# A change to a kernel

A Trainium2 kernel in raw Bass for eight cores. Each change is traced through the code before it is run; then its result is given, and at the end why.

## The inputs

From the reference program:

~~~python
D_MODEL = 1024
BATCH = 32
SEQ = 2048
DEPTH = 1
HEAD_DIM = 64
N_HEADS = D_MODEL // HEAD_DIM
NSA_HEADS = N_HEADS // 2
SB_HEADS = N_HEADS - NSA_HEADS
NSA_KV_GROUPS = 2
NSA_REP = NSA_HEADS // NSA_KV_GROUPS
CMP_BLOCK = 32
CMP_STRIDE = 16
CMP_HIDDEN = 256
SEL_BLOCK = 64
SEL_TOP = 8
SEL_QBLK = 32
WINDOW = 512
QBLK = 128
N_BUCKETS = 32
MAX_DISTANCE = 128
D_FF = 2816
CONV_WIDTH = 3
EPS = 1e-6
NEG_INF = -1e30
FORCED_BONUS = 1e6
NSA_WIDTH = NSA_HEADS * HEAD_DIM
SB_WIDTH = SB_HEADS * HEAD_DIM
KV_WIDTH = NSA_KV_GROUPS * HEAD_DIM
GATE_WIDTH = NSA_HEADS * 3
IN_SPLIT_SIZES = (NSA_WIDTH, KV_WIDTH, KV_WIDTH, KV_WIDTH, KV_WIDTH, KV_WIDTH, KV_WIDTH,
                  GATE_WIDTH, SB_WIDTH, SB_WIDTH, SB_WIDTH)
IN_COLS = sum(IN_SPLIT_SIZES)
def setup_inputs(seed: int = 0) -> dict:
    key = jax.random.key(seed)
    ks = jax.random.split(key, 24)
    f32 = jnp.float32
    L = DEPTH
    def normal(k, shape, scale):
        return jax.random.normal(k, shape, f32) * scale
    def gain(k, shape):
        return 1.0 + 0.02 * jax.random.normal(k, shape, f32)
    return {
        'x': normal(ks[0], (BATCH, SEQ, D_MODEL), 1.0),
        'norm1_w': gain(ks[1], (L, D_MODEL)),
        'w_in': normal(ks[2], (L, D_MODEL, IN_COLS), D_MODEL ** -0.5),
        'cmp_pos_k': normal(ks[3], (L, CMP_BLOCK, HEAD_DIM), 0.1),
        'cmp_pos_v': normal(ks[4], (L, CMP_BLOCK, HEAD_DIM), 0.1),
        'cmp_k_w1': normal(ks[5], (L, CMP_BLOCK * HEAD_DIM, CMP_HIDDEN), (CMP_BLOCK * HEAD_DIM) ** -0.5),
        'cmp_k_w2': normal(ks[6], (L, CMP_HIDDEN, HEAD_DIM), CMP_HIDDEN ** -0.5),
        'cmp_v_w1': normal(ks[7], (L, CMP_BLOCK * HEAD_DIM, CMP_HIDDEN), (CMP_BLOCK * HEAD_DIM) ** -0.5),
        'cmp_v_w2': normal(ks[8], (L, CMP_HIDDEN, HEAD_DIM), CMP_HIDDEN ** -0.5),
        'gate_b': normal(ks[9], (L, GATE_WIDTH), 0.01),
        'nsa_out_norm_w': gain(ks[10], (L, NSA_WIDTH)),
        'sb_out_norm_w': gain(ks[11], (L, SB_WIDTH)),
        'w_out': normal(ks[12], (L, D_MODEL, D_MODEL), D_MODEL ** -0.5),
        'norm2_w': gain(ks[13], (L, D_MODEL)),
        'w_up': normal(ks[14], (L, D_MODEL, 2 * D_FF), D_MODEL ** -0.5),
        'conv_w': normal(ks[15], (L, CONV_WIDTH, 2 * D_FF), CONV_WIDTH ** -0.5),
        'conv_b': normal(ks[16], (L, 2 * D_FF), 0.01),
        'w_down': normal(ks[17], (L, D_FF, D_MODEL), D_FF ** -0.5),
        'rel_bias': normal(ks[18], (N_BUCKETS, NSA_HEADS), 0.1),
        'final_norm_w': gain(ks[19], (D_MODEL,)),
    }
~~~

## The kernel

This version passes the check below. Parts that the changes do not touch are left out, as marked.

~~~python
import numpy as np
from contextlib import ExitStack
import concourse.bass as bass
import concourse.mybir as mybir
from concourse.bass_utils import run_bass_kernel_spmd
F32 = mybir.dt.float32
BF16 = mybir.dt.bfloat16
AF = mybir.ActivationFunctionType
ALU = mybir.AluOpType
AX = mybir.AxisListType
T = 2048
D = 1024
DFF = 2816
NCORE = 8
NEG = -30000.0
EPS = 1e-6
ENGS = ['pe', 'act', 'dve', 'pool', 'sp']
CH = 4096
NWS = 5
class Task:
    def __init__(self, eng, prio, grp, cost, r, w, ops):
        self.eng, self.prio, self.grp, self.cost, self.r, self.w, self.ops = eng, prio, grp, cost, r, w, ops
        self.nbytes = 0
def _hpush(h, x):
    h.append(x)
    i = len(h) - 1
    while i > 0:
        p = (i - 1) // 2
        if h[p] <= h[i]:
            break
        h[p], h[i] = h[i], h[p]
        i = p
# ... lines 33 to 130 left out
class Sched:
    def __init__(self):
        self.prog = {e: [] for e in ENGS}
        self.cnt = {e: 0 for e in ENGS}
        self.seen = {e: {} for e in ENGS}
        self.lastw = {}
        self.readers = {}
        self.dcnt = {}
        self.targets = {e: set() for e in ENGS}
        self.rec = None
        self.prio = 0.0
        self.grp = 0
    def _collect(self, r, w):
        deps = set()
        for k in r:
            deps.update(self.lastw.get(k, ()))
        for k in w:
            deps.update(self.lastw.get(k, ()))
            deps.update(self.readers.get(k, ()))
        return deps
# ... lines 151 to 165 left out
    def _record(self, opid, r, w):
        for k in r:
            self.readers.setdefault(k, set()).add(opid)
        for k in w:
            self.lastw[k] = {opid}
            self.readers[k] = set()
    def brk(self):
        self.grp += 1
    def fence(self, old, new):
        if self.rec is not None:
            self.rec.append(Task('fence', self.prio, self.grp, 0.0, set(), set(old) | set(new), [(tuple(old), tuple(new))]))
            return
        deps = self._collect((), list(old) + list(new))
        for k in new:
            self.lastw[k] = set(deps)
            self.readers[k] = set()
# ... lines 182 to 197 left out
    def dma(self, eng, out, in_, slot, r=(), w=(), nbytes=262144):
        if self.rec is not None:
            t = Task(eng, self.prio, self.grp, 0.55 if eng == 'pool' else 0.06, set(r), set(w), [(out, in_, slot, r, w)])
            t.nbytes = nbytes
            self.rec.append(t)
            self.brk()
            return
        waits = self._waits(eng, self._collect(r, w))
        n = self.dcnt.get(slot, 0) + 1
        self.dcnt[slot] = n
        src = ('dma', slot)
        self.prog[eng].append((waits, (lambda e, o=out, i=in_: e.dma_start(out=o, in_=i)), (src, n)))
        self._record((src, n), r, w)
    def flush(self):
# ... lines 212 to 236 left out
    def emit(self, nc, st):
        sems = {}
        def getsem(key):
            if key not in sems:
                sems[key] = st.enter_context(nc.semaphore("s%d" % len(sems)))
            return sems[key]
# ... lines 243 to 246 left out
        def wait_of(src, v):
            if isinstance(src, tuple):
                return getsem(src), 16 * v
            k = rank[src][v]
            return getsem((src, k // CH)), k % CH + 1
# ... lines 252 to 266 left out
        def run(name, e):
            for ws, fn, inc in plan[name]:
                for (s, v) in ws:
                    e.wait_ge(s, v)
                if fn is not None:
                    ins = fn(e)
                    if inc is not None:
                        ins.then_inc(inc[0], inc[1])
        block = st.enter_context(nc.Block())
        @block.tensor
        def _(e):
            run('pe', e)
        @block.scalar
        def _(e):
            run('act', e)
        @block.vector
        def _(e):
            run('dve', e)
        @block.gpsimd
        def _(e):
            run('pool', e)
        @block.sync
        def _(e):
            run('sp', e)
class Arena:
    def __init__(self, t, nelem_bf16):
        self.t = t
        self.n = nelem_bf16
        self.off = 0
        self.peak = 0
    def mark(self):
        return self.off
    def release(self, m):
        self.off = m
# ... lines 301 to 322 left out
def _t5_bucket_np(dist):
    n = np.maximum(dist, 0)
    nf = np.maximum(n, 1).astype(np.float32)
    lb = 16 + (np.log(nf / 16.0) / np.log(8.0) * 16.0).astype(np.int32)
    lb = np.minimum(lb, 31)
    return np.where(n < 16, n, lb)
def _win_chunks():
    ch = []
    for c in range(4):
        ch.append(list(range(128 * c, 128 * c + 128)))
    for g in range(2):
        ch.append(list(range(512 + 64 * g, 576 + 64 * g)) + list(range(640 + 64 * g, 704 + 64 * g)))
    ch.append(list(range(768, 896)))
    ch.append(list(range(1024, 1152)))
    for c in range(8):
        ch.append(list(range(1304 + 128 * c, 1304 + 128 * c + 128)))
    return ch
TA_COLS = list(range(896, 1024)) + list(range(1152, 1280)) + list(range(1280, 1304))
TB_COLS = list(range(2328, 2840))
# ... lines 342 to 405 left out
    cp = np.stack([cw[0], cw[1], cw[2], cb], axis=1).reshape(44, 128, 4).transpose(1, 0, 2)
# ... lines 407 to 409 left out
def build_program(nseq):
    nc = bass.Bass("TRN2", target_bir_lowering=False)
    S = Sched()
    dr = {}
    def din(name, shape):
        dr[name] = nc.dram_tensor(name, list(shape), F32, kind="ExternalInput").ap()
        return dr[name]
# ... lines 417 to 448 left out
    out_d = nc.dram_tensor("out", [nseq, T, D], F32, kind="ExternalOutput").ap()
    st = ExitStack()
    NEL = 106000
    arena_t = st.enter_context(nc.sbuf_tensor("arena", [128, NEL], BF16))
    A = Arena(arena_t, NEL)
    PSA = st.enter_context(nc.psum_tensor("ps", [128, 8, 512], F32))
    PS = [PSA[:, i, :] for i in range(8)]
    def psf(b):
        return PS[b]
    def psb(b):
        return PS[b].bitcast(BF16)
    def nel(ap):
        k = 1
        for q_ in ap.shape[1:]:
            k *= q_
        return k
    def mm(out, lhsT, rhs, start, stop, r, w, skip=False, half=False):
        c_ = max(0.07, 0.00043 * nel(out)) * (0.5 if half else 1.0)
        S.op('pe', lambda e, o=out, l=lhsT, rr=rhs, s0=start, s1=stop, sk=skip: e.matmul(o, lhsT=l, rhs=rr, start=s0, stop=s1, skip_group_check=sk), r=r, w=w, cost=c_)
    def tp(out, in_, idn, r, w):
        S.op('pe', lambda e, o=out, i=in_, d=idn: e.transpose(o, i, d), r=r, w=w, cost=0.12)
    def act(out, in_, func, r, w, bias=None, scale=None, accum=None, eng='act'):
        kw = {}
        if bias is not None:
            kw['bias'] = bias
        if scale is not None:
            kw['scale'] = scale
        if accum is not None:
            kw['accum_out'] = accum
        S.op('act', lambda e, o=out, i=in_, f=func, k=kw: e.activation(out=o, in_=i, func=f, **k), r=r, w=w, cost=0.18 + 0.00084 * nel(out) + (0.2 if accum is not None else 0.0))
    def vcost(eng, out, *ins):
        per = 0.0021 if eng == 'pool' else (0.00053 if all(q_.dtype == BF16 for q_ in (out,) + ins) else 0.00106)
        return 0.16 + per * nel(out)
    def tt(eng, out, in0, in1, op, r, w):
        S.op(eng, lambda e, o=out, a=in0, b=in1, p=op: e.tensor_tensor(out=o, in0=a, in1=b, op=p), r=r, w=w, cost=vcost(eng, out, in0, in1))
    def ts(eng, out, in0, s1, s2, op0, op1, r, w):
        if s2 is None:
            S.op(eng, lambda e, o=out, a=in0, s=s1, p=op0: e.tensor_single_scalar(out=o, in_=a, scalar=s, op=p), r=r, w=w, cost=vcost(eng, out, in0))
        else:
            S.op(eng, lambda e, o=out, a=in0, x1=s1, x2=s2, p0=op0, p1=op1: e.tensor_scalar(out=o, in0=a, scalar1=x1, scalar2=x2, op0=p0, op1=p1), r=r, w=w, cost=vcost(eng, out, in0))
    def stt(eng, out, in0, scalar, in1, op0, op1, r, w):
        S.op(eng, lambda e, o=out, a=in0, s=scalar, b=in1, p0=op0, p1=op1: e.scalar_tensor_tensor(out=o, in0=a, scalar=s, in1=b, op0=p0, op1=p1), r=r, w=w, cost=vcost(eng, out, in0))
    def cp(eng, out, in_, r, w):
        if eng == 'act':
            S.op('act', lambda e, o=out, i=in_: e.copy(out=o, in_=i), r=r, w=w, cost=0.18 + 0.00084 * nel(out))
        else:
            S.op(eng, lambda e, o=out, i=in_: e.tensor_copy(out=o, in_=i), r=r, w=w, cost=vcost(eng, out, in_))
    def rsq(vec, scale, key):
        act(vec, vec, AF.Ln, [key], [key], bias=EPS, scale=scale)
        act(vec, vec, AF.Exp, [key], [key], scale=-0.5)
    def run_pipeline(items, lags):
        n = len(items)
        L = max(lags)
        for s_ in range(n + L):
            for j_, lag in enumerate(lags):
                k = s_ - lag
                if 0 <= k < n:
                    items[k][j_]()
    def run_sched(items):
        ev = {}
        for k, stages in enumerate(items):
            for (lag, prio, fn) in stages:
                ev.setdefault(k + lag, []).append((prio, k, len(ev), fn))
        for s_ in sorted(ev):
            for e_ in sorted(ev[s_], key=lambda q: q[:2]):
                e_[3]()
    def memset(eng, ap, val, w):
        S.op(eng, lambda e, a=ap, v=val: e.memset(a, v), r=(), w=w, cost=0.1 + 0.0005 * nel(ap))
    def recip(v, key):
        S.op('dve', lambda e, v=v: e.reciprocal(out=v, in_=v), r=[key], w=[key], cost=0.17 + 0.0011 * nel(v))
    def reduce_add(out, in_, r, w):
        S.op('dve', lambda e, o=out, i=in_: e.tensor_reduce(out=o, in_=i, axis=AX.X, op=ALU.add), r=r, w=w, cost=0.16 + 0.00106 * nel(in_))
    ident = A.alloc([128], BF16)
# ... lines 522 to 527 left out
    strict = A.alloc([128], BF16)
    wincorr = A.alloc([128], BF16)
    band = A.alloc([224], BF16)
    patc = A.alloc([8, 512], BF16)
    addc = A.alloc([16, 32], F32)
    corr = A.alloc([8, 256], BF16)
    vcA = A.alloc([2, 97], BF16)
    b31c = A.alloc([8], F32)
# ... lines 536 to 538 left out
    onormw = A.alloc([512], F32)
    w2k = A.alloc([2, 128], BF16)
    w2v = A.alloc([2, 64], BF16)
    cbrow = A.alloc([256], F32)
# ... lines 543 to 545 left out
    S.rec = []
    S.prio = 1.0
    def ld(eng, dst, src, slot, wkey):
        S.dma(eng, dst, src, slot=slot, r=ld_after, w=wkey if isinstance(wkey, list) else [wkey], nbytes=512 * nel(dst))
    ld_after = []
    vck = [('vc', Q) for Q in range(4)]
    S.prio = -2.0
    ld('pool', ident, cid_d, 'c0', 'ident')
    ld('sp', normw1, n1_d[0:1, :].partition_broadcast(128), 'c10', 'normw1')
    S.prio = 1.0
# ... lines 556 to 558 left out
    def init_late():
        ld_after.append(('ub0', 1))
        S.prio = 1.0
        init_consts()
        S.prio = 0.0
    m0 = A.mark()
    corg = A.alloc([8, 256], F32)
    patg = A.alloc([8, 512], F32)
    cmk = A.alloc([256], F32)
    pmk = A.alloc([512], F32)
    posT = A.alloc([32], BF16)
    posB = A.alloc([32, 64], BF16)
    m0e = A.mark()
    A.release(m0)
    def init_consts():
        ld('sp', b31c, b31_d[0:1, :].partition_broadcast(128), 'c17', 'b31c')
        ld('pool', wincorr, cwc_d, 'c3', 'wincorr')
        ld('pool', band[0:42], cbd_d, 'c4', 'band')
        ld('sp', addc.rearrange("p a b -> p (a b)"), cadd_d, 'c5', 'addc')
        ld('pool', vcA[:, 0, 65:97], covl_d, 'c6', vck)
        ld('pool', vcA[:, 1, 65:97], covl_d, 'c7', vck)
        ld('sp', onormw, on_d[0:1, 0:512].partition_broadcast(128), 'c13', 'onormw')
        ld('pool', w2k.rearrange("p a b -> p (a b)"), w2k_d.rearrange("p a b -> p (a b)"), 'c14', 'w2k')
        ld('pool', w2v.rearrange("p a b -> p (a b)"), w2v_d.rearrange("p a b -> p (a b)"), 'c15', 'w2v')
        ld('pool', posT, posT_d, 'c16', 'posT')
        ld('sp', corg.rearrange("p a b -> p (a b)"), cor_d.rearrange("p a b -> p (a b)"), 'c18', 'corg')
        ld('sp', cmk, ccm_d, 'c23', 'cmk')
        ld('sp', patg[0:42].rearrange("p a b -> p (a b)"), pat_d.rearrange("p a b -> p (a b)"), 'c19', 'patg')
        ld('sp', pmk[0:42], cpm_d, 'c24', 'pmk')
        for h in range(8):
            stt('dve', corr[:, h, :], corg[:, h, :], b31c[:, h:h + 1], cmk, ALU.subtract, ALU.add, ['corg', 'b31c', 'cmk'], ['corr'])
        for h in range(8):
            stt('dve', patc[0:42, h, :], patg[0:42, h, :], b31c[0:42, h:h + 1], pmk[0:42], ALU.subtract, ALU.add, ['patg', 'b31c', 'pmk'], ['patc'])
        cp('dve', posB, posT.unsqueeze(2).to_broadcast([128, 32, 64]), ['posT'], ['posB'])
        S.prio = 2.0
        ld('pool', tri, ctri_d, 'c1', 'tri')
        ld('pool', trix, ctrx_d, 'c20', 'trix')
        ld('pool', strict, cstr_d, 'c2', 'strict')
        ld('sp', identf, cid_d, 'c21', 'identf')
        for e in range(2):
            for f in range(2):
                memset('dve', ones2[64 * e:64 * e + 64, f:f + 1], 1.0 if e == f else 0.0, ['ones2'])
        ld('sp', onormT, onT_d, 'c22', 'onormT')
        ld('sp', convp.rearrange("p a b -> p (a b)"), cp_d.rearrange("p a b -> p (a b)"), 'c9', 'convp')
    S.prio = -1.0
# ... lines 604 to 609 left out
    def w_load(src):
        k = wstate['issued']
        S.dma('pool', ws[k % NWS], src, slot='ws%d' % (k % NWS), w=[('ws', k % NWS)], nbytes=262144)
        wstate['issued'] = k + 1
    def w_issue():
        k = wstate['mlp']
        if k < len(mlp_plan):
            wstate['mlp'] = k + 1
            w_load(mlp_plan[k])
    def w_get():
        k = wstate['next']
        wstate['next'] = k + 1
        assert k < wstate['issued']
        return ws[k % NWS].rearrange("p (a b) -> p a b", a=8), ('ws', k % NWS)
    lo64, hi64 = slice(0, 64), slice(64, 128)
    groups = {}
    def buf(group, shape, dtype, keys):
        o0 = A.off
        ap = A.alloc(shape, dtype)
        groups.setdefault(group, []).append((o0, A.off, list(keys)))
        return ap
    live = [(m0, m0e, ['corg', 'patg', 'cmk', 'pmk', 'posT', 'posB'])]
    def claim(group):
        for (o0, o1, keys) in groups[group]:
# ... lines 634 to 650 left out
    qa = buf('att1', [8, 512], BF16, ['qa', ('qm', 0), ('qm', 1)])
    ksA = buf('att1', [2, 2048], BF16, ['ksM'] + [('ks', Q) for Q in R4])
    kwA = buf('att1', [2, 2, 512], BF16, [('kw', 0), ('kw', 1)])
    kcvcT = buf('att1', [16, 33, 2], BF16, ['kcvc', 'kch'])
    kcmpT = buf('att1', [2, 128], BF16, [('kc', Q) for Q in R4])
# ... lines 656 to 660 left out
    PT = [buf('n', [2, 512], BF16, [('PT', k)]) for k in range(4)]
# ... lines 662 to 685 left out
    geluT = buf('c', [2, 128], BF16, ['geluT'])
# ... lines 687 to 736 left out
    def utb(Q):
        return uTs[1 if Q == 1 else 0]
    def utk(Q):
        return ('uT', 1 if Q == 1 else 0)
    def mixk(Q):
        return [('mix', Q)] + ([('uT', 1)] if Q == 3 else [])
    def fbank(ring):
        pos['f'] += 1
        return ring[pos['f'] % len(ring)]
    def evac(eng, dst, src, scale, rk, wk):
        if eng == 'act':
            act(dst, src, AF.Copy, rk, wk, scale=scale)
        else:
            ts('dve', dst, src, scale, None, ALU.mult, None, rk, wk)
    def chain(bk, n, l_fn, r_fn, rk):
        for dc in range(8):
            if dc == 4:
                S.brk()
                S.prio += 1.0
            mm(psf(bk)[:, 0:n], l_fn(dc), r_fn(dc), dc == 0, dc == 7, rk, [('ps', bk)])
        S.brk()
    def proj_F(Q, ch, ring, engs, parts):
        def go():
            w_load(win_d[ch].rearrange("p a b -> p (a b)"))
            wch, wk = w_get()
            bk = fbank(ring)
            chain(bk, 512, lambda dc: wch[:, dc, :], lambda dc: utb(Q)[:, dc, :], [wk, utk(Q)])
            eng = engs[pos['f'] % len(engs)]
            for (dst, src, scale, keyw) in parts:
                evac(eng, dst, src(psf(bk)), scale, [('ps', bk)], [keyw])
        return go
    def norm1_units(b, Q, ring):
        units = []
        for il in range(4):
            def mk(il=il):
                i = 4 * Q + il
                xb, kx = xb4[il % 2], ('xb4', il % 2)
                ub, ku = ub3[il % 2], ('ub', il % 2)
                if Q < 3:
                    xb, kx = xb0[il % 3], ('xb0', il % 3)
                    ub, ku = ub0[il % 2], ('ub0', il % 2)
                kr = ('rstd', i)
                rc = rstd[:, i:i + 1]
                def go():
                    S.dma('sp', xb, x_d[b, 128 * i:128 * i + 128, :], slot='y%d' % (il % 3 if Q < 3 else 4 + il % 2), w=[kx], nbytes=524288)
                    if Q < 3:
                        act(ub, xb, AF.Square, [kx], [ku, kr], accum=rc)
                    else:
                        tt('dve', xsq, xb, xb, ALU.mult, [kx], ['xsq'])
                        reduce_add(rc, xsq, ['xsq'], [kr])
                    rsq(rc, 1.0 / D, kr)
                    stt('dve', ub, xb, rc, normw1, ALU.mult, ALU.mult, [kx, kr, 'normw1'], [ku])
                    bk = fbank(ring)
                    S.brk()
                    for dc in range(8):
                        tp(psb(bk)[:, dc * 128:(dc + 1) * 128], ub[:, dc * 128:(dc + 1) * 128], ident, [ku, 'ident'], [('ps', bk)])
                    S.brk()
                    cp('dve', utb(Q)[:, :, 128 * il:128 * il + 128], psb(bk).rearrange("p (a b) -> p a b", a=8), [('ps', bk)], [utk(Q)])
                return go
            units.append(mk())
        return units
    def projn_units(Q, ring, engs):
        units = []
        for c in range(4):
            units.append(proj_F(Q, c, ring, engs, [(qa[0:64, 2 * c + e, :], (lambda p, e=e: p[64 * e:64 * e + 64, :]), 0.125, 'qa') for e in range(2)]))
        for g in range(2):
            units.append(proj_F(Q, 4 + g, ring, engs, [(kcvcT[:, :, 1:33, g].rearrange("p j n -> p n j"), (lambda p: p.rearrange("p (n j) -> p n j", j=16)), 1.0, 'kcvc')]))
        units.append(proj_F(Q, 6, ring, engs, [(ksA[0:64, g, 512 * Q:512 * Q + 512], (lambda p, g=g: p[64 * g:64 * g + 64, :]), 1.0, ('ks', Q)) for g in range(2)]))
        units.append(proj_F(Q, 7, ring, engs, [(kwA[0:64, g, Q % 2, :], (lambda p, g=g: p[64 * g:64 * g + 64, :]), 1.0, ('kw', Q % 2)) for g in range(2)]))
        for il in range(4):
            def mk(il=il):
                i = 4 * Q + il
                def go():
                    bk = fbank(ring)
                    chain(bk, 280, lambda dc: utb(Q)[:, dc, 128 * il:128 * il + 128], lambda dc: wta[:, dc, :], ['wta', utk(Q)])
                    cp('dve', vAll[:, i, :, :, 0:64], psf(bk)[:, 0:256].rearrange("p (v g d) -> p v g d", v=2, g=2), [('ps', bk)], [('va', Q)])
                    tt('dve', gT[:, i, :], psf(bk)[:, 256:280], gateb, ALU.add, [('ps', bk), 'gateb'], [('gT', Q)])
                    if il == 3:
                        gv = gT[:, 4 * Q:4 * Q + 4, :]
                        act(gv, gv, AF.Exp, [('gT', Q)], [('gT', Q)], scale=-1.0)
                        ts('dve', gv, gv, 1.0, None, ALU.add, None, [('gT', Q)], [('gT', Q)])
                        recip(gv, ('gT', Q))
                return go
            units.append(mk())
        return units
    def comp_units(Q, ring):
        w1_, w1k = (w1s0, 'w1s0') if Q == 0 else (w1sb, 'w1sb')
        def c0():
            S.dma('pool', w1_.rearrange("p a b -> p (a b)"), w1_d.rearrange("p a b -> p (a b)"), slot=w1k, w=[w1k], nbytes=2097152)
        def c1():
            bk = fbank(ring)
            for i in range(32):
# ... lines 829 to 831 left out
                for kv in range(2):
                    rows = slice(64 * kv, 64 * kv + 64)
                    mm(psf(bk)[rows, 0:256], kcvcT[rows, i % 16, i // 16:i // 16 + 32, :].rearrange("p n g -> p (n g)"), w1_[rows, i, :], i == 0, i == 31, [w1k, 'kcvc', 'kch'], [('ps', bk)], skip=True, half=True)
            S.brk()
            if Q < 3:
                cp('dve', kcvcT[:, :, 0, :], kcvcT[:, :, 32, :], ['kcvc'], ['kch'])
            tt('dve', gx, psf(bk)[:, 0:256], cbrow, ALU.add, [('ps', bk), 'cbrow'], ['gx'])
            tt('dve', gt_, gx, gx, ALU.mult, ['gx'], ['gt'])
# ... lines 840 to 842 left out
            ts('dve', gt_, gt_, 1.0, None, ALU.add, None, ['gt'], ['gt'])
            recip(gt_, 'gt')
            tt('dve', gel, gx, gt_, ALU.mult, ['gx', 'gt'], ['gel'])
        def c2():
            bk = fbank(ring)
            for hcc in range(2):
                tp(psb(bk)[:, 128 * hcc:128 * hcc + 128], gel[:, 128 * hcc:128 * hcc + 128], ident, ['gel', 'ident'], [('ps', bk)])
            S.brk()
            cp('dve', geluT.rearrange("p a b -> p (a b)"), psb(bk)[:, 0:256], [('ps', bk)], ['geluT'])
        def c3():
            bk = fbank(ring)
            for hcc in range(2):
                mm(psf(bk)[0:64, 0:64], w2k[:, hcc, 0:64], geluT[:, hcc, 0:64], hcc == 0, hcc == 1, ['w2k', 'geluT'], [('ps', bk)], skip=True)
            S.brk()
            cp('dve', kcmpT[0:64, :, 32 * Q:32 * Q + 32], psf(bk)[0:64, 0:64].rearrange("p (n g) -> p g n", g=2), [('ps', bk)], [('kc', Q)])
            if Q == 0:
                memset('dve', kcmpT[0:64, :, 0:1], 0.0, [('kc', 0)])
        def c4():
            bk = fbank(ring)
            for g in range(2):
                for hcc in range(2):
                    mm(psf(bk)[0:32, 64 * g:64 * g + 64], geluT[:, hcc, 64 + g:128:2], w2v[:, hcc, :], hcc == 0 and g == 0, hcc == 1, ['w2v', 'geluT'], [('ps', bk)], skip=True)
            S.brk()
            cp('dve', vcA[32 * Q:32 * Q + 32, :, 0:64], psf(bk)[0:32, 0:128].rearrange("p (g d) -> p g d", g=2), [('ps', bk)], [('vc', Q)])
            if Q == 0:
                memset('dve', vcA[0:1, :, 0:64], 0.0, [('vc', 0)])
        return [c0, c1, c2, c3, c4]
    def projs_units(Q, ring, engs):
        def w0():
            S.dma('pool', wtb.rearrange("p a b -> p (a b)"), wtb_d.rearrange("p a b -> p (a b)"), slot='wtb', w=['wtb'], nbytes=1048576)
        units = [w0]
        for il in range(4):
            def mk(il=il):
                i = 4 * Q + il
                def go():
                    bk = fbank(ring)
                    chain(bk, 512, lambda dc: utb(Q)[:, dc, 128 * il:128 * il + 128], lambda dc: wtb[:, dc, :], ['wtb', utk(Q)])
                    cp(engs[pos['f'] % len(engs)], vS[:, i, :], psf(bk), [('ps', bk)], [('vs', Q)])
                return go
            units.append(mk())
        return units
    def projqk_units(Q, hps, ring, engs):
        units = []
        for c in hps:
            units.append(proj_F(Q, 8 + c, ring, engs, [(qsT[:, c, :], (lambda p: p), 0.125, ('qs', c))]))
            units.append(proj_F(Q, 12 + c, ring, engs, [(ksbT[:, c, 512 * Q:512 * Q + 512], (lambda p: p), 1.0, ('kb', Q, c))]))
        return units
    st_ = {'f': 0}
    def zslot():
        pos['z'] += 1
        return 2 * (pos['z'] % 2)
    OB = 4
    okeys = [('ps', 4), ('ps', 5)]
    def finalize(g, rp, branch, Q):
        on, kon = onsa2[g], ('onsa', g)
# ... lines 898 to 900 left out
        OO = PSA[:, OB:OB + 2, :].rearrange("p e (a c) -> p e a c", a=4)
        h0 = 4 * g + 2 * rp
        ts('dve', rd, OO[:, :, :, 64], 1e-30, None, ALU.max, None, okeys, [('rd', f)])
        recip(rd, ('rd', f))
        gv = gT.rearrange("p a (h b) -> p b h a", b=3)[:, branch, h0:h0 + 2, 4 * Q:4 * Q + 4]
        tt('dve', sc, rd, gv, ALU.mult, [('rd', f), ('gT', Q)], [('sc', f)])
        ov = on.rearrange("p (a r) d -> p r a d", a=4)[:, 2 * rp:2 * rp + 2, :, :]
        scb = sc.unsqueeze(3).to_broadcast([128, 2, 4, 64])
        if branch == 0:
            tt('dve', impS[g][:, 2 * rp:2 * rp + 2, :, :], OO[:, :, :, 65:97], rd.unsqueeze(3).to_broadcast([128, 2, 4, 32]), ALU.mult, okeys + [('rd', f)], [('imp', g)])
        if branch == 2:
            tt('dve', ov, OO[:, :, :, 0:64], scb, ALU.mult, okeys + [('sc', f)], [kon])
        else:
            tt('dve', tm, OO[:, :, :, 0:64], scb, ALU.mult, okeys + [('sc', f)], [('tm', f)])
            tt('dve', ov, ov, tm, ALU.add, [('tm', f), kon], [kon])
    def topk(g, Q, ring):
# ... lines 917 to 919 left out
        for tl in range(4):
            S.op('dve', lambda e, tl=tl, sc_=sc_: e.max(out=top8[:, tl, :], in_=sc_[:, tl, :]), r=[ksc], w=['top8'], cost=0.2)
        ts('dve', thr, top8[:, :, 7], -5e29, None, ALU.max, None, ['top8'], ['thr'])
        tt('dve', negm[g], sc_, thr.unsqueeze(2).to_broadcast([128, 4, 32]), ALU.is_lt, [ksc, 'thr'], [('negm', g)])
        bk = fbank(ring)
        S.brk()
        for tl in range(4):
            tp(psb(bk)[0:32, tl * 128:tl * 128 + 128], negm[g][:, tl, :], ident, [('negm', g), 'ident'], [('ps', bk)])
        S.brk()
        cp('dve', qa[64:96, 4 * g:4 * g + 4, :], psb(bk)[0:32, 0:512].unsqueeze(1).to_broadcast([32, 4, 512]), [('ps', bk)], [('qm', g)])
    def headnorm(g, Q, ring):
        on, kon = onsa2[g], ('onsa', g)
# ... lines 932 to 935 left out
        tt('dve', nmb[g], sqt.rearrange("p (a r) d -> p a (r d)", a=4),
           onormw[:, 256 * g:256 * g + 256].unsqueeze(1).to_broadcast([128, 4, 256]), ALU.mult, ['sqt', 'onormw'], [('nm', g)])
        bk = fbank(ring)
        S.brk()
        for cc in range(2):
            for tl in range(4):
                tp(psb(bk)[:, 512 * cc + 128 * tl:512 * cc + 128 * tl + 128], nmb[g][:, tl, 128 * cc:128 * cc + 128], ident, [('nm', g), 'ident'], [('ps', bk)])
        S.brk()
        cp('act', mixT[:, 2 * g:2 * g + 2, 512 * Q:512 * Q + 512], psb(bk).rearrange("p (a b) -> p a b", a=2), [('ps', bk)], mixk(Q))
    def at(p0, lag):
        S.brk()
        S.prio = p0 + lag
    def cmp_item(Q, g, rp, k_, ring):
        def go(p0):
            zb = zslot()
            zk = [('ps', zb), ('ps', zb + 1)]
            pt, pk = PT[k_ % 4], ('PT', k_ % 4)
            nv = 32 * Q + 32
            hh = [4 * g + 2 * rp, 4 * g + 2 * rp + 1]
            kck = [('kc', q_) for q_ in range(Q + 1)]
            at(p0, 0)
            for e in range(2):
                mm(psf(zb + e)[0:nv, :], kcmpT[0:64, g, 0:nv], qa[0:64, hh[e], :], True, False, kck + ['qa'], [zk[e]])
            for e in range(2):
                mm(psf(zb + e)[0:nv, :], band[0:42, 96 - 32 * Q:96 - 32 * Q + nv], patc[0:42, hh[e], :], False, True, ['band', 'patc'], [zk[e]])
            act(pt[0:nv], PSA[0:nv, zb:zb + 2, :], AF.Exp, zk, [pk])
            at(p0, 2)
            for e in range(2):
                O = psf(OB + e).rearrange("p (a c) -> p a c", a=4)
                for tl in range(4):
                    mm(O[:, tl, 0:97], pt[0:nv, e, 128 * tl:128 * tl + 128], vcA[0:nv, g, :], tl == 0, tl == 3, [pk] + [('vc', q_) for q_ in range(Q + 1)], [okeys[e]], skip=True)
            at(p0, 2)
            finalize(g, rp, 0, Q)
            if rp == 1:
                at(p0, 4)
                topk(g, Q, ring)
        return go
    def att_item(Q, g, rp, branch, segs, first, last, k_, ring):
        def go(p0):
            zb = zslot()
            zk = [('ps', zb), ('ps', zb + 1)]
            pt, pk = PT[k_ % 4], ('PT', k_ % 4)
            hh = [4 * g + 2 * rp, 4 * g + 2 * rp + 1]
            lo = 128 * min(sg[1] for sg in segs)
            hi = 128 * (max(sg[2] for sg in segs) + 1)
            at(p0, 0)
            for e in range(2):
                ops = []
                for (c, t0, t1) in segs:
                    if branch == 1:
                        kT, kk = ksA[0:96, g, 128 * c:128 * c + 128], [('ks', c // 4), 'ksM']
                    else:
                        kT, kk = kwA[0:96, g, c // 4 % 2, 128 * (c % 4):128 * (c % 4) + 128], [('kw', c // 4 % 2)]
                    ops.append((kT, qa[0:96, hh[e], 128 * t0:128 * t1 + 128], 128 * t0, 128 * t1 + 128, kk + ['qa', ('qm', g)]))
                for (c, t0, t1) in segs:
                    a0, a1 = max(t0, c - 4 * Q), min(t1, c + 1 - 4 * Q)
                    if a0 <= a1:
                        o0 = a0 + 4 * Q - c
                        ops.append((ident, corr[:, hh[e], 128 * o0:128 * o0 + 128 * (a1 - a0 + 1)], 128 * a0, 128 * a1 + 128, ['ident', 'corr']))
                    if branch == 2 and t0 <= c + 4 - 4 * Q <= t1:
                        tw = c + 4 - 4 * Q
                        ops.append((ident, wincorr, 128 * tw, 128 * tw + 128, ['ident', 'wincorr']))
                for n_, (l_, r_, c0, c1, kk) in enumerate(ops):
                    mm(psf(zb + e)[:, c0:c1], l_, r_, n_ == 0, n_ == len(ops) - 1, kk, [zk[e]], skip=True)
            act(pt[:, :, lo:hi], PSA[:, zb:zb + 2, lo:hi], AF.Exp, zk, [pk])
            at(p0, 2)
            st0 = first
            for e in range(2):
                O = psf(OB + e).rearrange("p (a c) -> p a c", a=4)
                st1 = st0
                for (c, t0, t1) in segs:
                    for tl in range(t0, t1 + 1):
                        mm(O[:, tl, 0:65], pt[:, e, 128 * tl:128 * tl + 128], vAll[:, c, 0 if branch == 1 else 1, g, :], st1, False, [pk, ('va', c // 4)], [okeys[e]], skip=True)
                        st1 = False
            if last:
                at(p0, 2)
                finalize(g, rp, branch, Q)
                if branch == 1 and rp == 1:
                    at(p0, 6)
                    headnorm(g, Q, ring)
        return go
    def win_segs(Q):
        if Q == 0:
            return [[(0, 0, 3)], [(1, 1, 3)], [(2, 2, 3)], [(3, 3, 3)]]
        return [[(4 * Q - 4, 0, 0), (4 * Q + 1, 1, 3)], [(4 * Q - 3, 0, 1), (4 * Q + 2, 2, 3)], [(4 * Q - 2, 0, 2), (4 * Q + 3, 3, 3)],
                [(4 * Q - 1, 0, 3)], [(4 * Q, 0, 3)]]
    def nsa_items(Q, ring):
        items = []
        for branch, gs in ((2, (0,)), (0, (0,)), (2, (1,)), (0, (1,)), (1, (0, 1))):
            for g in gs:
                for rp in range(2):
                    if branch == 0:
                        items.append(cmp_item(Q, g, rp, len(items), ring))
                        continue
                    sl = win_segs(Q) if branch == 2 else [[(c, max(0, c - 4 * Q), 3)] for c in range(4 * Q + 4)]
                    for n_, segs in enumerate(sl):
                        items.append(att_item(Q, g, rp, branch, segs, n_ == 0, n_ == len(sl) - 1, len(items), ring))
        return items
    def sb_item(Q, hp, c, k_, ring):
        def go(p0):
            lo = 128 * (max(c, 4 * Q) - 4 * Q)
            zb = 0
            E, SP, X = Eb[k_ % 3], SPb[k_ % 3], Xb[k_ % 3]
            kE, kS, kX = ('E', k_ % 3), ('SP', k_ % 3), ('X', k_ % 3)
            diag = c >= 4 * Q
            first = (c == 4 * Q + 3)
            zk = [('ps', zb), ('ps', zb + 1)]
            ck = [('ps', 4), ('ps', 5)]
            hs = [lo64, hi64]
            at(p0, 0)
            for e in range(2):
                mm(psf(zb + e)[:, lo:512], ksbT[hs[e], hp, 128 * c:128 * c + 128], qsT[hs[e], hp, lo:512], True, not diag, [('kb', c // 4, hp), ('qs', hp)], [zk[e]], half=True)
            if diag:
                for e in range(2):
                    mm(psf(zb + e)[:, lo:lo + 128], ident, strict, False, True, ['ident', 'strict'], [zk[e]])
            act(E[:, :, lo:512], PSA[:, zb:zb + 2, lo:512], AF.Exp, zk, [kE])
            act(SP[:, :, lo:512], E[:, :, lo:512], AF.Ln, [kE], [kS], bias=1.0)
            at(p0, 1)
            for e in range(2):
                mm(psf(4 + e)[:, lo:512], tri, SP[:, e, lo:512], first, c == 0, ['tri', kS], [ck[e]], skip=True)
            act(X[:, :, lo:512], PSA[:, 4:6, lo:512], AF.Exp, ck, [kX], scale=-1.0)
            tt('dve', X[:, :, lo:512], E[:, :, lo:512], X[:, :, lo:512], ALU.mult, [kE, kX], [kX])
            at(p0, 1.5)
            if c > 0:
                for e in range(2):
                    mm(psf(4 + e)[:, lo:512], trix, SP[:, e, lo:512], False, False, ['trix', kS], [ck[e]], skip=True)
            at(p0, 2)
            for e in range(2):
                mm(psf(6)[hs[e], lo:512], vS[:, c, 128 * hp + 64 * e:128 * hp + 64 * e + 64], X[:, e, lo:512], first, c == 0, [kX, ('vs', c // 4)], [('ps', 6)], skip=True, half=True)
            if c == 0:
                ob, ko = osb[hp % 2], ('osb', hp % 2)
                cp('dve', ob, psf(6), [('ps', 6)], [ko])
                tt('dve', rsd, ob, ob, ALU.mult, [ko], ['rsd'])
                at(p0, 4)
                nb = fbank(ring)
                for tl in range(4):
                    mm(psf(nb)[:, 2 * tl:2 * tl + 2], rsd[:, 128 * tl:128 * tl + 128], ones2, tl == 0, tl == 3, ['ones2', 'rsd'], [('ps', nb)], skip=True)
                at(p0, 4)
                act(rsm, psf(nb)[:, 0:8], AF.Ln, [('ps', nb)], ['rsm'], bias=EPS, scale=1.0 / 64)
                act(rsm, rsm, AF.Exp, ['rsm'], ['rsm'], scale=-0.5)
                S.brk()
                for tl in range(4):
                    for e in range(2):
                        mm(psf(nb)[hs[e], 128 * tl:128 * tl + 128], rsm[:, 2 * tl + e:2 * tl + e + 1].to_broadcast([128, 64]), identf, tl == 0, tl == 3, ['rsm', 'identf'], [('ps', nb)], skip=True, half=True)
                S.brk()
                stt('dve', mixT[:, 4 + hp, 512 * Q:512 * Q + 512], ob, onormT[:, 4 + hp:5 + hp], psf(nb), ALU.mult, ALU.mult, [ko, 'onormT', ('ps', nb)], mixk(Q))
        return go
    def sb_items(Q, ring):
        items = []
        for hp in range(4):
            for c in range(4 * Q + 3, -1, -1):
                items.append(sb_item(Q, hp, c, len(items), ring))
        return items
# ... lines 1089 to 1091 left out
        for (units, f0, f1) in fills:
# ... lines 1093 to 1107 left out
    def out_units(b, i, ring, busy):
# ... lines 1109 to 1111 left out
        rc, kr = rstd[:, i:i + 1], ('rstd', i)
        def u_h(half):
            def go():
                if half == 0:
                    S.dma('sp', xb, x_d[b, 128 * i:128 * i + 128, :], slot='hx%d' % (i % 2), w=[kx], nbytes=524288)
                bk = fbank(ring)
                for c in range(8):
                    if c == 4:
                        S.brk()
                        S.prio += 1.0
                    mm(psf(bk), mixT[:, c, 128 * i:128 * i + 128], wout[:, c, 512 * half:512 * half + 512], c == 0, c == 7, [('mix', i // 4), 'wout'], [('ps', bk)])
                S.brk()
                sl = slice(512 * half, 512 * half + 512)
                tt('dve', h_[:, sl], psf(bk), xb[:, sl], ALU.add, [('ps', bk), kx], [kh])
            return go
        def u_n():
            S.dma('sp', out_d[b, 128 * i:128 * i + 128, :], h_, slot='hst%d' % (i % 3), r=[kh], w=[('outh', i)], nbytes=524288)
            if busy:
                tt('pool', xb, h_, h_, ALU.mult, [kh], [kx])
                reduce_add(rc, xb, [kx], [kr])
            else:
                act(ub, h_, AF.Square, [kh], [ku, kr], accum=rc)
            rsq(rc, 1.0 / D, kr)
            stt('dve', ub, h_, rc, normw2, ALU.mult, ALU.mult, [kh, kr, 'normw2'], [ku])
        def u_t():
            bk = fbank(ring)
            S.brk()
            for dc in range(8):
                tp(psb(bk)[:, dc * 128:(dc + 1) * 128], ub[:, dc * 128:(dc + 1) * 128], ident, [ku, 'ident'], [('ps', bk)])
            S.brk()
            cp('dve' if busy or i % 2 else 'act', u2T[:, :, 128 * i:128 * i + 128], psb(bk).rearrange("p (a b) -> p a b", a=8), [('ps', bk)], [('u2', i)])
        return [u_h(0), u_h(1), u_n, u_t]
    def out_seq(b, tiles, ring, busy):
        us = [out_units(b, i, ring, busy) for i in tiles]
        seq = []
        for k in range(len(us) + 1):
            if k < len(us):
                seq += us[k][:3]
            if k > 0:
                seq.append(us[k - 1][3])
        return seq
    def actT(j):
        return actL[:, j, :] if j < 16 else actH[:, j - 16, :]
    def up_items(b, blk):
        items = []
        for j in range(22):
            def go(p0, j=j):
                n_ = j % 2
                for which, accs, fc in ((0, accg, j), (1, accv_, 22 + j)):
                    wch, wk = w_get()
                    pb = 4 * n_ + 2 * which
                    gk = [('ps', pb), ('ps', pb + 1)]
                    for half in range(2):
                        at(p0, 0)
                        c0 = 1024 * blk + 512 * half
                        for dc in range(8):
                            mm(psf(pb + half), wch[:, dc, :], u2T[:, dc, c0:c0 + 512], dc == 0, dc == 7, [wk] + [('u2', i) for i in range(c0 // 128, c0 // 128 + 4)], [gk[half]])
                    G = PSA[:, pb:pb + 2, :].rearrange("p a b -> p (a b)")
                    ac, ak = accs[n_], ('acc', which, n_)
                    act(ac, G, AF.Identity, gk + ['convp'], [ak], bias=convp[:, fc, 3:4], scale=convp[:, fc, 2:3])
                    stt('dve', ac[:, 1:1024], G[:, 0:1023], convp[:, fc, 1:2], ac[:, 1:1024], ALU.mult, ALU.add, gk + ['convp', ak], [ak])
                    stt('dve', ac[:, 2:1024], G[:, 0:1022], convp[:, fc, 0:1], ac[:, 2:1024], ALU.mult, ALU.add, gk + ['convp', ak], [ak])
                    if blk == 0:
                        cp('dve', halo[:, fc, :], G[:, 1022:1024], gk + [ak], [('halo', fc)])
                    else:
                        stt('dve', ac[:, 0:2], halo[:, fc, :], convp[:, fc, 0:1], ac[:, 0:2], ALU.mult, ALU.add, [('halo', fc), 'convp', ak], [ak])
                        stt('dve', ac[:, 0:1], halo[:, fc, 1:2], convp[:, fc, 1:2], ac[:, 0:1], ALU.mult, ALU.add, [('halo', fc), 'convp', ak], [ak])
                    w_issue()
                act(accg[n_], accg[n_], AF.Silu, [('acc', 0, n_)], [('acc', 0, n_)])
                tt('pool', actT(j), accg[n_], accv_[n_], ALU.mult, [('acc', 0, n_), ('acc', 1, n_)], [('act', j)])
                if blk == 0:
                    S.dma('pool', wdn[:, j, :], wdn_d[j], slot='wdn%d' % (j % 4), r=[('act', max(0, j - 2))], w=[('wdn', j)], nbytes=262144)
            items.append(go)
        return items
    def down_items(b, blk):
        items = []
        for tl in range(8):
            i = 8 * blk + tl
            for half in range(2):
                def go(p0, tl=tl, i=i, half=half):
                    xb, kx = dxb[i % 2], ('dx', i % 2)
                    ob, ko = dob[i % 2], ('do', i % 2)
                    kf = ('fx', i)
                    if half == 0:
                        S.dma('sp', xb, out_d[b, 128 * i:128 * i + 128, :], slot='dx%d' % (i % 2), r=[('outh', i)], w=[kx], nbytes=524288)
                    pb = 4 + (2 * tl + half) % 4
                    at(p0, 0)
                    for j in range(22):
                        if j in (8, 16, 20):
                            S.brk()
                        mm(psf(pb), actT(j)[:, 128 * tl:128 * tl + 128], wdn[:, j, 512 * half:512 * half + 512], j == 0, j == 21, [('act', j), ('wdn', j)], [('ps', pb)])
                    S.brk()
                    sl = slice(512 * half, 512 * half + 512)
                    tt('dve', xb[:, sl], psf(pb), xb[:, sl], ALU.add, [('ps', pb), kx], [kx])
                    if half == 1:
                        act(ob, xb, AF.Square, [kx], [ko, kf], accum=fx[:, i:i + 1])
                        rsq(fx[:, i:i + 1], 1.0 / D, kf)
                        stt('dve', ob, xb, fx[:, i:i + 1], normwf, ALU.mult, ALU.mult, [kx, kf, 'normwf'], [ko])
                        S.dma('sp', out_d[b, 128 * i:128 * i + 128, :], ob, slot='ost%d' % (i % 2), r=[ko], w=[('outf', i), ('outh', i)], nbytes=524288)
                items.append(go)
        return items
    def prelude(b, ring):
        def p0():
            claim('att1')
            claim('x0')
            S.dma('pool', wta.rearrange("p a b -> p (a b)"), wta_d.rearrange("p a b -> p (a b)"), slot='wta', w=['wta'], nbytes=573440)
            for g in range(2):
                S.dma('pool', ksA[64:96, g, :], cblk_d, slot='blk%d' % g, w=['ksM'])
            memset('dve', kwA[64:96].rearrange("p a b c -> p (a b c)").bitcast(F32), 0.0, [('kw', 0), ('kw', 1)])
            memset('dve', qa[64:96].rearrange("p a b -> p (a b)").bitcast(F32), 0.0, [('qm', 0), ('qm', 1)])
            memset('dve', vAll[:, :, :, :, 64:65], 1.0, [('va', Q) for Q in range(4)])
            memset('dve', kcvcT[:, :, 0:1, :], 0.0, ['kch'])
        def p1():
            claim('w10')
            comp_units(0, ring)[0]()
        def p2():
            bk = fbank(ring)
            for i in range(32):
                for kv in range(2):
                    rows = slice(64 * kv, 64 * kv + 64)
                    mm(psf(bk)[rows, 0:256], posB[rows, i, :], w1s0[rows, i, :], i == 0, i == 31, ['w1s0', 'posB'], [('ps', bk)], skip=True, half=True)
            S.brk()
            cp('dve', cbrow, psf(bk)[:, 0:256], [('ps', bk)], ['cbrow'])
        return [p0] + norm1_units(b, 0, ring) + ([init_late] if b == 0 else []) + [p1] + projn_units(0, ring, ['act', 'dve']) + ([p2] if b == 0 else [])
    RP = [0, 1, 2, 3]
# ... lines 1237 to 1240 left out
    for b in range(nseq):
        S.prio = pos['p'] + 0.5
# ... lines 1243 to 1249 left out
        for Q in range(4):
            claim('n')
            claim('wtb')
            RN, RS = [6, 7], [2, 3, 7]
# ... lines 1254 to 1264 left out
            claim('s')
            units = projqk_units(Q, range(nh, 4), RS, ['dve'])
            if Q < 3:
                cu = comp_units(Q + 1, RS)
                def c_1(cu=cu):
                    claim('c')
                    cu[1]()
                units += [cu[0]] + ([] if early else norm1_units(b, Q + 1, RS)) + projn_units(Q + 1, RS, ['act', 'dve'] if Q == 0 else ['dve']) + [c_1] + cu[2:]
            else:
                def o_0():
                    claim('u2')
                    claim('out')
                    S.dma('pool', wout, wout_d.rearrange("c p n -> p c n"), slot='wout', w=['wout'], nbytes=2097152)
                    S.dma('sp', normw2, n2_d[0:1, :].partition_broadcast(128), slot='nw2', w=['normw2'], nbytes=524288)
# ... lines 1279 to 1302 left out
_CACHE = {}
def kernel(**inputs):
    x = np.ascontiguousarray(np.asarray(inputs['x'], dtype=np.float32))
    B = x.shape[0]
# ... lines 1307 to 1320 left out
~~~

## The check

Each version is built for the chip and then run in the instruction-level simulator with its race detector on. The run must end, and the outputs must be finite and agree with the reference within bounds. A version can fail by a data race, a semaphore race, a deadlock, NaN or inf, wrong values, a read of memory that it has not written, or a refusal by the build. The simulator fills memory that was never written with NaN and refuses most reads of bytes that still belong to an earlier tile. The race detector takes semaphore waits and drains, with what follows from them, as order. Queue order serves between TensorE's matmuls and transposes, except in the row-tile case below; on another engine it does not order a compute instruction's write after an earlier compute instruction's read, whatever the distance. It also counts as data races, when nothing orders them, two engines on one PSUM bank and 32-partition quadrant, reads included; two matmuls from different row tiles of one tiling mode into one bank and quadrant; and two Pool instructions in which different Q7 cores both read or both write the same 16 partitions, the cores being counted from each operand's start partition. A wait on an engine's compute instruction covers its earlier compute instructions. Most reads of SBUF or PSUM bytes last written under another tensor's name are refused, padding included.

## Change 1, to the kernel above

~~~diff
--- before.py
+++ after.py
@@ -798,11 +798,11 @@
     def projn_units(Q, ring, engs):
         units = []
         for c in range(4):
-            units.append(proj_F(Q, c, ring, engs, [(qa[0:64, 2 * c + e, :], (lambda p, e=e: p[64 * e:64 * e + 64, :]), 0.125, 'qa') for e in range(2)]))
+            units.append(proj_F(Q, c, ring, engs, [(qa[0:64, 2 * c + e, :], (lambda p, e=e: p[64 * e:64 * e + 64, :]), 0.125, 'qa') for e in range(2)] + [(patc[64:128, c, :], (lambda p: p[64:128, :]), 0.125, 'q2')]))
         for g in range(2):
             units.append(proj_F(Q, 4 + g, ring, engs, [(kcvcT[:, :, 1:33, g].rearrange("p j n -> p n j"), (lambda p: p.rearrange("p (n j) -> p n j", j=16)), 1.0, 'kcvc')]))
         units.append(proj_F(Q, 6, ring, engs, [(ksA[0:64, g, 512 * Q:512 * Q + 512], (lambda p, g=g: p[64 * g:64 * g + 64, :]), 1.0, ('ks', Q)) for g in range(2)]))
-        units.append(proj_F(Q, 7, ring, engs, [(kwA[0:64, g, Q % 2, :], (lambda p, g=g: p[64 * g:64 * g + 64, :]), 1.0, ('kw', Q % 2)) for g in range(2)]))
+        units.append(proj_F(Q, 7, ring, engs, [(kwA[64 * e:64 * e + 64, g, Q % 2, :], (lambda p, g=g: p[64 * g:64 * g + 64, :]), 1.0, ('kw', Q % 2)) for e in range(2) for g in range(2)]))
         for il in range(4):
             def mk(il=il):
                 i = 4 * Q + il
@@ -852,11 +852,11 @@
         def c3():
             bk = fbank(ring)
             for hcc in range(2):
-                mm(psf(bk)[0:64, 0:64], w2k[:, hcc, 0:64], geluT[:, hcc, 0:64], hcc == 0, hcc == 1, ['w2k', 'geluT'], [('ps', bk)], skip=True)
+                mm(psf(bk)[:, 0:64], w2k[:, hcc, :], geluT[:, hcc, 0:64], hcc == 0, hcc == 1, ['w2k', 'geluT'], [('ps', bk)], skip=True)
             S.brk()
-            cp('dve', kcmpT[0:64, :, 32 * Q:32 * Q + 32], psf(bk)[0:64, 0:64].rearrange("p (n g) -> p g n", g=2), [('ps', bk)], [('kc', Q)])
+            cp('dve', kcmpT[:, :, 32 * Q:32 * Q + 32], psf(bk)[:, 0:64].rearrange("p (n g) -> p g n", g=2), [('ps', bk)], [('kc', Q)])
             if Q == 0:
-                memset('dve', kcmpT[0:64, :, 0:1], 0.0, [('kc', 0)])
+                memset('dve', kcmpT[:, :, 0:1], 0.0, [('kc', 0)])
         def c4():
             bk = fbank(ring)
             for g in range(2):
@@ -945,6 +945,9 @@
     def at(p0, lag):
         S.brk()
         S.prio = p0 + lag
+    qk = ['qa', 'q2']
+    def qe(e, h, c0, c1):
+        return qa[0:64, h, c0:c1] if e == 0 else patc[64:128, h // 2, c0:c1]
     def cmp_item(Q, g, rp, k_, ring):
         def go(p0):
             zb = zslot()
@@ -955,7 +958,7 @@
             kck = [('kc', q_) for q_ in range(Q + 1)]
             at(p0, 0)
             for e in range(2):
-                mm(psf(zb + e)[0:nv, :], kcmpT[0:64, g, 0:nv], qa[0:64, hh[e], :], True, False, kck + ['qa'], [zk[e]])
+                mm(psf(zb + e)[0:nv, :], kcmpT[64 * e:64 * e + 64, g, 0:nv], qe(e, hh[0], 0, 512), True, False, kck + [qk[e]], [zk[e]], half=True)
             for e in range(2):
                 mm(psf(zb + e)[0:nv, :], band[0:42, 96 - 32 * Q:96 - 32 * Q + nv], patc[0:42, hh[e], :], False, True, ['band', 'patc'], [zk[e]])
             act(pt[0:nv], PSA[0:nv, zb:zb + 2, :], AF.Exp, zk, [pk])
@@ -979,24 +982,25 @@
             lo = 128 * min(sg[1] for sg in segs)
             hi = 128 * (max(sg[2] for sg in segs) + 1)
             at(p0, 0)
+            ops = []
+            for (c, t0, t1) in segs:
+                for e in range(2):
+                    if branch == 1:
+                        ops.append((e, ksA[0:96, g, 128 * c:128 * c + 128], qa[0:96, hh[e], 128 * t0:128 * t1 + 128], 128 * t0, 128 * t1 + 128, [('ks', c // 4), 'ksM', 'qa', ('qm', g)], False))
+                    else:
+                        ops.append((e, kwA[64 * e:64 * e + 64, g, c // 4 % 2, 128 * (c % 4):128 * (c % 4) + 128], qe(e, hh[0], 128 * t0, 128 * t1 + 128), 128 * t0, 128 * t1 + 128, [('kw', c // 4 % 2), qk[e]], True))
             for e in range(2):
-                ops = []
-                for (c, t0, t1) in segs:
-                    if branch == 1:
-                        kT, kk = ksA[0:96, g, 128 * c:128 * c + 128], [('ks', c // 4), 'ksM']
-                    else:
-                        kT, kk = kwA[0:96, g, c // 4 % 2, 128 * (c % 4):128 * (c % 4) + 128], [('kw', c // 4 % 2)]
-                    ops.append((kT, qa[0:96, hh[e], 128 * t0:128 * t1 + 128], 128 * t0, 128 * t1 + 128, kk + ['qa', ('qm', g)]))
                 for (c, t0, t1) in segs:
                     a0, a1 = max(t0, c - 4 * Q), min(t1, c + 1 - 4 * Q)
                     if a0 <= a1:
                         o0 = a0 + 4 * Q - c
-                        ops.append((ident, corr[:, hh[e], 128 * o0:128 * o0 + 128 * (a1 - a0 + 1)], 128 * a0, 128 * a1 + 128, ['ident', 'corr']))
+                        ops.append((e, ident, corr[:, hh[e], 128 * o0:128 * o0 + 128 * (a1 - a0 + 1)], 128 * a0, 128 * a1 + 128, ['ident', 'corr'], False))
                     if branch == 2 and t0 <= c + 4 - 4 * Q <= t1:
                         tw = c + 4 - 4 * Q
-                        ops.append((ident, wincorr, 128 * tw, 128 * tw + 128, ['ident', 'wincorr']))
-                for n_, (l_, r_, c0, c1, kk) in enumerate(ops):
-                    mm(psf(zb + e)[:, c0:c1], l_, r_, n_ == 0, n_ == len(ops) - 1, kk, [zk[e]], skip=True)
+                        ops.append((e, ident, wincorr, 128 * tw, 128 * tw + 128, ['ident', 'wincorr'], False))
+            of = [[n_ for n_, o_ in enumerate(ops) if o_[0] == e] for e in range(2)]
+            for n_, (e, l_, r_, c0, c1, kk, hf) in enumerate(ops):
+                mm(psf(zb + e)[:, c0:c1], l_, r_, n_ == of[e][0], n_ == of[e][-1], kk, [zk[e]], skip=True, half=hf)
             act(pt[:, :, lo:hi], PSA[:, zb:zb + 2, lo:hi], AF.Exp, zk, [pk])
             at(p0, 2)
             st0 = first
@@ -1217,7 +1221,6 @@
             S.dma('pool', wta.rearrange("p a b -> p (a b)"), wta_d.rearrange("p a b -> p (a b)"), slot='wta', w=['wta'], nbytes=573440)
             for g in range(2):
                 S.dma('pool', ksA[64:96, g, :], cblk_d, slot='blk%d' % g, w=['ksM'])
-            memset('dve', kwA[64:96].rearrange("p a b c -> p (a b c)").bitcast(F32), 0.0, [('kw', 0), ('kw', 1)])
             memset('dve', qa[64:96].rearrange("p a b -> p (a b)").bitcast(F32), 0.0, [('qm', 0), ('qm', 1)])
             memset('dve', vAll[:, :, :, :, 64:65], 1.0, [('va', Q) for Q in range(4)])
             memset('dve', kcvcT[:, :, 0:1, :], 0.0, ['kch'])
~~~

### Trace

1. The diff, hunk by hunk.
- `projn_units`: q chunks c = 0..3 get a third evacuation, PSUM partitions 64:128 into `patc[64:128, c, :]`, key `'q2'`. Chunk 7 is evacuated four times, into `kwA[64e:64e+64, g, Q%2, :]`.
- `c3`: the matmul takes `w2k[:, hcc, :]` (128 columns) and writes `psf(bk)[:, 0:64]`. The copy and the memset cover all 128 partitions of `kcmpT`.
- New `qk` and `qe`: e = 0 reads `qa[0:64, h]`, e = 1 reads `patc[64:128, h // 2]`.
- `cmp_item`: head e uses `kcmpT[64e:64e+64]` and `qe(e, hh[0], ...)`, into bank `zb + e`.
- `att_item`: one `ops` list for both e. Branch 2 contracts over 64 rows at partition 64e. Start and stop flags come from `of[e]`.
- `prelude`: the memset of `kwA[64:96]` is removed.

2. Does `qe` pick the right head? Chunk c holds head 2c on partitions 0:64 and head 2c+1 on 64:128, as `qa[0:64, 2 * c + e, :]` from `p[64 * e:64 * e + 64, :]` shows. So `patc[64:128, c]` holds head 2c+1, scaled by 0.125. With `hh[0] = 4g + 2rp`: g=0, rp=0 gives index 0, head 1 = hh[1]. g=1, rp=0 gives index 2, head 5. g=1, rp=1 gives index 3, head 7. For e = 0, `qa[0:64, hh[0]]` is the old operand. The heads match.

3. Do the new bytes of `patc` collide with anything? `patc = A.alloc([8, 512], BF16)` sits before `m0`, outside every claimed group. `init_consts` writes `patc[0:42, h, :]` under `'patc'` and the band matmul reads `patc[0:42, hh[e], :]`. Partitions 64:128 are disjoint from these. Every write and read of the new region carries `'q2'`, so `_collect` puts the read after the write and the next Q's write after the readers. All accesses go through the single tensor `arena`, so no tensor name changes.

4. The third evacuation runs on the same `eng` as the other two and reads `('ps', bk)`. No second engine enters that bank. PSUM 64:128 to SBUF 64:128 is legal for ScalarE and VectorE. In chunk 7 the pair e=1, g=0 copies PSUM 0:64 to SBUF 64:128. It has one input, from PSUM, so the rule on two SBUF inputs does not apply, and both starts are quadrant boundaries. `e` and `g` in the destination are evaluated at once and `g` is bound in the lambda.

5. The removed memset. It zeroed `kwA[64:96]` so that the mask rows `qa[64:96]` added nothing in the 96-row contraction. Branch 2 now contracts 64 rows, so the mask rows are absent and the sum is unchanged. Is `kwA[64:128]` written before it is read? Q=0 reads c = 0..3, slot 0, written by `projn_units(0)`. Q=1 reads c = 0..3 (slot 0) and 4..7 (slot 1, from `projn_units(1)`). Q=3 reads slots 0 and 1, from Q=2 and Q=3. The waits carried by the memset were on `('kw', 0)` and `('kw', 1)`. The evacuations write the same keys and inherit whatever `claim('att1')` fenced. The dropped read of `('qm', g)` matches a read that no longer happens.

6. `c3` and `w2k`. The tile is `A.alloc([2, 128], BF16)` and is loaded whole by `ld('pool', w2k.rearrange(...), w2k_d...)`, so columns 64:128 are written. The reference weight is 256 by 64, hence 64 columns per hcc. What `_prep_weights` puts in columns 64:128 is left out. The new code needs a copy of columns 0:64 there. The width of 128 fits such a copy, but no printed line shows it. The output [128, 64] fp32 lies in one bank, with start on hcc 0 clearing all four quadrants. The copy fills `kcmpT[:, :, 32Q:32Q+32]`, and `cmp_item` reads columns 0:nv under `kck` for q ≤ Q.

7. Row tiles in `cmp_item`. The e=0 matmul has both operands at partition 0, and e=1 has both at partition 64, as the tile position requires. The Trainium skill, "PSUM — Partial Sum Buffer", states that two TensorE writes from different row tiles of one tiling mode into one bank and quadrant collide. Here e=0 goes to bank `zb` and e=1 to bank `zb + 1`, with zb in {0, 2}, so the two are apart.

8. The band matmuls follow directly. For e=1: `mm(psf(zb + e)[0:nv, :], band[0:42, ...], patc[0:42, hh[e], :], False, True, ...)`. The contraction is 42 rows from partition 0, which spans two 32-row groups, a 64-row tile at row 0. Its output is bank `zb + 1`, partitions 0:nv. The changed matmul for e=1 wrote bank `zb + 1`, partitions 0:nv, from a 64-row tile at row 64. Both have nv output partitions, so the column tiling is equal as well. Q=0: nv=32, quadrant 0 shared. Q=1: nv=64, two quadrants. Q=3: nv=128, all four. Before the change both matmuls sat at row 0, the same row tile.

9. What orders the two? The PE sequence is e0 (row 0, bank zb), e1 (row 64, bank zb+1), band e0 (row 0, bank zb), band e1 (row 0, bank zb+1). No `S.brk()` or other engine's instruction stands between them. Both write key `zk[1]`, so `_collect` returns a PE-to-PE dependency. `_waits` is left out, and whether it emits a semaphore for such a pair is not shown. The band matmul's other keys, `'band'` and `'patc'`, were written at init and say nothing of the e=1 matmul. On the printed lines only queue order connects the pair, and the check does not accept queue order across row tiles. This is a bank and quadrant conflict between row tile 64 and row tile 0, in every `cmp_item`.

10. `att_item`, branch 2. For Q=1, first item, segs (0,0,0) and (5,1,3): ops 0 and 2 are e=0 into bank zb, ops 1 and 3 are e=1 into bank zb+1, each bank from one row tile. The `ident` matmuls contract 128 rows, a different tiling mode, outside the quoted rule. `of[0][0] = 0` and `of[1][0] = 1` set start once per bank. Op 2 writes columns 128:512 on cleared bits and overwrites, and the `corr` terms accumulate on written columns. Reuse of a bank by a later item waits on the Exp read of `zk`, which itself waited on PE. Branch 1 keeps its operands and only the order is interleaved.

11. Weighing. Heads, keys, first writes and accumulation flags all hold. Two doubts remain. The content of `w2k` columns 64:128 is unseen and could only give wrong values at the end of the run. The pair in steps 8 and 9 would be met far earlier, in `cmp_item` for Q=0, g=0, rp=0, after the first window items, and on every schedule that keeps the four matmuls in their group. It would be cleared only by a PE-to-PE wait in unseen lines or by 42 rows counting as another tiling mode. The forecast is a data race on PSUM bank `zb + 1`.

Verdict before the run: it fails with a data race (chance of passing: 27 in 100).

### Result

The version failed with a data race.

~~~text
PsumBankConflict: PSUM bank conflict (core 0): PE WRITE(ps) and the earlier PE WRITE(ps) both use PSUM bank 3, partitions 0-31, and nothing orders them: the earlier instruction is PE instruction #356 and engine PE is only synchronized with PE instructions through #328. PSUM collision: two Tensor Engine matmuls from different row tiles (stationary operands at SBUF partitions 64 and 0, tiling mode 64x32) write the same PSUM bank quadrant (partitions 0-31 and 0-31) without ordering. The PE array runs different row tiles of one tiling mode concurrently; on trn2 this is NRT error 1004 (PSUM_COLLISION) at 4 or more fp32 columns per matmul and silently wrong sums at 1-2 columns.
Prior Instruction I-445 :  PE Matmult out=[dt.float32@ps_set+1536:[[4096, 32], [1, 512]]] in=[dt.bfloat16@arena_set+6785156:[[106000, 64], [1, 512]], dt.bfloat16@arena_set+6833830:[[106000, 64], [1, 32]]] start_tensor_calc=True stop_tensor_calc=False tile_size=(64, 32) tile_position=(64, 0) 
Current Instruction I-448 :  PE Matmult out=[dt.float32@ps_set+1536:[[4096, 32], [1, 512]]] in=[dt.bfloat16@arena_set+1668:[[106000, 42], [1, 512]], dt.bfloat16@arena_set+1028:[[106000, 42], [1, 32]]] start_tensor_calc=False stop_tensor_calc=True tile_size=(64, 32) tile_position=(0, 0)  update:S[s2]++1
~~~

## Trying a fix

Steps 8 and 9 found it: bank 3 is `zb + 1` with zb = 2. I-445, at partition 64, is the changed e = 1 matmul; I-448, at 0, is its band matmul. Both have tiling mode 64x32; PE is only synchronized through #328, not #356.

~~~diff
--- before.py
+++ after.py
@@ -575,4 +575,5 @@
         ld('pool', wincorr, cwc_d, 'c3', 'wincorr')
         ld('pool', band[0:42], cbd_d, 'c4', 'band')
+        ld('pool', band[64:106], cbd_d, 'c4b', 'band')
         ld('sp', addc.rearrange("p a b -> p (a b)"), cadd_d, 'c5', 'addc')
         ld('pool', vcA[:, 0, 65:97], covl_d, 'c6', vck)
@@ -589,5 +590,6 @@
             stt('dve', corr[:, h, :], corg[:, h, :], b31c[:, h:h + 1], cmk, ALU.subtract, ALU.add, ['corg', 'b31c', 'cmk'], ['corr'])
         for h in range(8):
-            stt('dve', patc[0:42, h, :], patg[0:42, h, :], b31c[0:42, h:h + 1], pmk[0:42], ALU.subtract, ALU.add, ['patg', 'b31c', 'pmk'], ['patc'])
+            pr, pc = (0, h) if h % 2 == 0 else (64, 4 + h // 2)
+            stt('dve', patc[pr:pr + 42, pc, :], patg[0:42, h, :], b31c[0:42, h:h + 1], pmk[0:42], ALU.subtract, ALU.add, ['patg', 'b31c', 'pmk'], ['patc'])
         cp('dve', posB, posT.unsqueeze(2).to_broadcast([128, 32, 64]), ['posT'], ['posB'])
         S.prio = 2.0
@@ -961,5 +963,5 @@
                 mm(psf(zb + e)[0:nv, :], kcmpT[64 * e:64 * e + 64, g, 0:nv], qe(e, hh[0], 0, 512), True, False, kck + [qk[e]], [zk[e]], half=True)
             for e in range(2):
-                mm(psf(zb + e)[0:nv, :], band[0:42, 96 - 32 * Q:96 - 32 * Q + nv], patc[0:42, hh[e], :], False, True, ['band', 'patc'], [zk[e]])
+                mm(psf(zb + e)[0:nv, :], band[64 * e:64 * e + 42, 96 - 32 * Q:96 - 32 * Q + nv], patc[64 * e:64 * e + 42, hh[0] if e == 0 else 4 + hh[0] // 2, :], False, True, ['band', 'patc'], [zk[e]])
             act(pt[0:nv], PSA[0:nv, zb:zb + 2, :], AF.Exp, zk, [pk])
             at(p0, 2)
~~~

Both writers of bank `zb + 1` now sit at partition 64, so queue order serves. Odd heads' patterns fill `patc[64:106, 4:8]`, beside the q rows in 0:4, so no space is added; one DMA slot is. The shifted vector output has all inputs at partition 0. The main remaining risk is `w2k` columns 64:128, likely a copy of the first 64 but not shown. Chance of passing: 84 in 100.

The patched version passed the check.

The run confirms that the band matmul for e=1 at partition 64, with its own rows of `band` and `patc`, ends the reported conflict and that the outputs agree with the reference; the patched version was not run on a chip. The patch cures the fault without a wait and keeps the whole change. It costs one more small load of `band`. The remark on `w2k` in the forecast was a guess at left-out lines.

## Why change 1 failed

The rule stands in the message and in the Trainium skill, "PSUM — Partial Sum Buffer": different row tiles of one tiling mode must not write one bank and quadrant unordered. Before the change both matmuls started at partition 0, one row tile, where queue order serves. The fault is not the simulator's alone: for two such matmuls that run together at 512 columns, both sources give error 1004 on trn2.

The trace in hindsight. Steps 8 and 9 decided it.

Step 9 rested on the left-out `_waits`; the message shows no wait covering the earlier matmul. It also settles step 11's other escape: 42 rows count as the same tiling mode as 64. Step 6 rested on the left-out `_prep_weights`; the patched version leaves `c3` as the change made it and agrees with the reference, so `w2k` columns 64:128 likely hold the copy. Step 10's reading that the 128-row `ident` matmuls fall outside the rule fits that pass, in the simulator only.

To carry over. When a matmul's operands move to another start partition and so to another row tile, list every other matmul into the same PSUM bank and quadrant, round its row count up to the tile size (42 rows gave 64), and, wherever the tiling mode is equal and the row start differs, look for an order that follows from a semaphore wait or a drain, or bring both matmuls into one row tile, as the patch does.
